# A change to a kernel

A Trainium2 kernel in raw Bass for eight cores. Each change is traced through the code before it is run; then its result is given, and at the end why.

## The inputs

From the reference program:

~~~python
D_MODEL = 1024
BATCH = 8
SEQ = 4096
DEPTH = 1
HEAD_DIM = 64
A_HEADS = D_MODEL // (2 * HEAD_DIM)
A_KV_HEADS = max(1, A_HEADS // 4)
A_WINDOW = 128
B_HEADS = D_MODEL // (2 * HEAD_DIM)
B_PATTERNS = ((128, 1), (512, 4), (2048, 16))
BLOCK = 128
ROPE_THETA = 10000.0
EPS = 1e-6
NEG = -1e30
A_WIDTH = A_HEADS * HEAD_DIM
A_KV_WIDTH = A_KV_HEADS * HEAD_DIM
B_WIDTH = B_HEADS * HEAD_DIM
MIX_WIDTH = A_WIDTH + B_WIDTH
IN_SPLITS = (A_WIDTH, A_KV_WIDTH, A_KV_WIDTH, A_WIDTH, B_WIDTH, B_WIDTH, B_WIDTH, B_WIDTH)
IN_WIDTH = sum(IN_SPLITS)
def setup_inputs(seed: int = 0) -> dict:
    key = jax.random.key(seed)
    ks = jax.random.split(key, 10)
    f32 = jnp.float32
    x = jax.random.normal(ks[0], (BATCH, SEQ, D_MODEL), f32)
    norm_gain = 1.0 + 0.1 * jax.random.normal(ks[1], (DEPTH, D_MODEL), f32)
    w_in = jax.random.normal(ks[2], (DEPTH, D_MODEL, IN_WIDTH), f32) * D_MODEL ** -0.5
    q_norm_a = 1.0 + 0.1 * jax.random.normal(ks[3], (DEPTH, HEAD_DIM), f32)
    k_norm_a = 1.0 + 0.1 * jax.random.normal(ks[4], (DEPTH, HEAD_DIM), f32)
    sinks_a = 0.5 * jax.random.normal(ks[5], (DEPTH, A_HEADS), f32)
    q_norm_b = 1.0 + 0.1 * jax.random.normal(ks[6], (DEPTH, HEAD_DIM), f32)
    k_norm_b = 1.0 + 0.1 * jax.random.normal(ks[7], (DEPTH, HEAD_DIM), f32)
    w_out = jax.random.normal(ks[8], (DEPTH, MIX_WIDTH, D_MODEL), f32) * MIX_WIDTH ** -0.5
    return {"x": x, "norm_gain": norm_gain, "w_in": w_in,
            "q_norm_a": q_norm_a, "k_norm_a": k_norm_a, "sinks_a": sinks_a,
            "q_norm_b": q_norm_b, "k_norm_b": k_norm_b, "w_out": w_out}
~~~

## The kernel

This version passes the check below. Parts that the changes do not touch are left out, as marked.

~~~python
import math
import numpy as np
import ml_dtypes
import concourse.bass as bass
import concourse.mybir as mybir
from collections import namedtuple
from contextlib import ExitStack
from concourse.bass_utils import run_bass_kernel_spmd
F32 = mybir.dt.float32
BF16 = mybir.dt.bfloat16
AF = mybir.ActivationFunctionType
ALU = mybir.AluOpType
S = 4096
D = 1024
E_IN = 3328
NCORES = 8
EPS = 1e-6
TB = 512
NTB = S // TB
NR, NA, NJJ = 4, 4, 32
C_QA, C_KA, C_VA, C_GA, C_QB, C_KB, C_VB, C_GB = 0, 512, 640, 768, 1280, 1792, 2304, 2816
QK = ([(C_QA + 128 * i, 0, "q", i) for i in range(4)] + [(C_KA, 1, "k", 0)]
      + [(C_QB + 128 * i, 2, "q", 4 + i) for i in range(4)]
      + [(C_KB + 128 * i, 3, "k", 1 + i) for i in range(4)])
NQK = len(QK)
GATE = [C_GA + 128 * i for i in range(4)] + [C_GB + 128 * i for i in range(4)]
# ... lines 27 to 45 stand in the diff
    sinT = dt("sinT", [128, S], F32, "ExternalInput")
    masks = dt("masks", [NMASK, 128, 2, 512], BF16, "ExternalInput")
    ident = dt("ident", [128, 128], BF16, "ExternalInput")
    bones = dt("bones", [128, 128], BF16, "ExternalInput")
    rmat = dt("rmat", [128, 128], BF16, "ExternalInput")
    out = dt("out", [S, D], F32, "ExternalOutput")
    QTs = dt("QTs", [8, 128, S], BF16, "Internal")
    KTs = dt("KTs", [5, 128, S], BF16, "Internal")
    GTs = dt("GTs", [8, 128, S], BF16, "Internal")
    Vs = dt("Vs", [S, 5, 128], BF16, "Internal")
    MTs = dt("MTs", [8, 128, S], BF16, "Internal")
    with ExitStack() as ctx:
        sem = lambda n: ctx.enter_context(nc.semaphore(n))
        sems = lambda n, k: [sem(f"{n}{i}") for i in range(k)]
# ... lines 60 to 66 stand in the diff
                                   Vs=Vs, MTs=MTs))
        output(nc, sem, sems, dict(x=x, MTs=MTs, out=out), wo16, d_wo)
    return nc
def project(nc, sem, sems, T, ident_sb, wo16, d_wo, d_const):
    with ExitStack() as c1:
# ... lines 72 to 120 stand in the diff
                e.wait_ge(s_vb, n * 4 + i + 1)
            elif kind == "va":
                e.wait_ge(s_va, n * 4 + i + 1)
            else:
                e.wait_ge(s_g16, n * 8 + i + 1)
        def tensor(e):
            def transposes(k):
                e.wait_ge(s_xs16, k + 1)
                if k == 0:
                    e.wait_ge(d_const, 5 * 16)
                if k >= 1:
                    e.wait_ge(s_xsT, k)
                for c in range(8):
                    i = e.transpose(out=tr_ps[:, c, :], in_=xs16[k % 4][:, c * 128:(c + 1) * 128], identity=ident_sb[:])
                i.then_inc(s_tr, 1)
            def project_fm(n, g, col):
# ... lines 137 to 143 stand in the diff
                i.then_inc(s_pj, 1)
            def norm_and_rotate(k):
                e.wait_ge(s_sq, k + 1)
                if k >= 2:
                    e.wait_ge(s_lnv, k - 1)
                e.matmul(ms_ps[k % 2][:], lhsT=bones_sb[:], rhs=sq16[k % NCH][:], start=True, stop=True).then_inc(s_ms, 1)
                e.wait_ge(s_qc, k + 1)
# ... lines 151 to 199 stand in the diff
                    e.wait_ge(d_const, 5 * 16)
                if k >= NCH:
                    e.wait_ge(s_ms, k - NCH + 1)
                e.activation(out=sq16[cs][:], in_=pj_ps[g % NPJ][:], func=AF.Square).then_inc(s_sq, 1)
                if k >= NCH:
                    e.wait_ge(s_rot, k - NCH + 1)
                gc = QK[i][1]
                e.activation(out=qc16[cs][:], in_=pj_ps[g % NPJ][:], func=AF.Identity,
                             scale=gv[:, gc:gc + 1]).then_inc(s_qc, 1)
            def inverse_norm(n, i):
                k = chain(n, i)
# ... lines 211 to 257 stand in the diff
                    e.wait_ge(d_cs[n % 2], 32 * (n // 2 + 1))
                if k >= NCH:
                    e.wait_ge(s_tc, k - NCH + 1)
                e.scalar_tensor_tensor(out=ta[cs][:], in0=pj_ps[g % NPJ][:], scalar=gv[:, gc:gc + 1], in1=cosb[n % 2][:],
                                       op0=ALU.mult, op1=ALU.mult).then_inc(s_ta, 1)
                e.wait_ge(s_rot, k + 1)
                e.tensor_tensor(out=tb[cs][:], in0=rot_ps[k % 2][:], in1=sinb[n % 2][:], op=ALU.mult).then_inc(s_tb, 1)
            def normalise(n, i):
# ... lines 266 to 367 stand in the diff
            block.vector(vector)
            block.gpsimd(gpsimd)
            block.sync(sync)
M_A1, M_B1, M_B4, M_B4F, M_B16, M_B16F = range(6)
NMASK = 6
LAG = 3
NWIN, NU = 2, 16
Job = namedtuple("Job", "u w c dil n r half mask col0 group first last")
Group = namedtuple("Group", "u w c kind n r last fin")
def make_jobs():
    jobs, groups = [], []
    for u in range(NU):
        w, c = u // 8, u % 8
        plans = []
        if c >= 4:
            for r in range(NR):
                plans.append(("res", 0, r, [(16, 0, r, h, M_B16, 0) for h in range(2)] if w else [(16, 0, r, 0, M_B16F, 0)]))
        for n in range(4 * w, 4 * w + 4):
            m1 = M_A1 if c < 4 else M_B1
            work = [(1, n, 0, h, m1, 128 if n == 0 and h == 0 else 0) for h in range(2)]
            if c >= 4:
                work += [(4, n, 0, h, M_B4, 0) for h in range(2)] if n else [(4, n, 0, 0, M_B4F, 0)]
            plans.append(("tok", n, 0, work))
        for kind, n, r, work in plans:
            for i, (dil, jn, jr, half, mask, col0) in enumerate(work):
                jobs.append(Job(u, w, c, dil, jn, jr, half, mask, col0, len(groups), i == 0, i == len(work) - 1))
            fin = sum(g.kind == "tok" for g in groups)
            groups.append(Group(u, w, c, kind, n, r, len(jobs) - 1, fin))
    return jobs, groups
JOBS, GROUPS_OUT = make_jobs()
NJ = len(JOBS)
ENDS = {g.last: i for i, g in enumerate(GROUPS_OUT)}
NFIN = sum(g.kind == "tok" for g in GROUPS_OUT)
UEND = [1 + max(k for k, j in enumerate(JOBS) if j.u == u) for u in range(NU)]
FEND = [4 * (u + 1) for u in range(NU)]
def attend(nc, sem, sems, T):
    with ExitStack() as c2:
        sb = lambda n, s, d: c2.enter_context(nc.sbuf_tensor(n, s, d))
        ps = lambda n, s, d: c2.enter_context(nc.psum_tensor(n, s, d))
        NP, W = 6, S // NWIN
# ... lines 408 to 418 left out
        tot = [sb(f"tot{i}", [128, 2, TB], F32) for i in range(2)]
        Rt = [sb(f"Rt{i}", [128, TB], F32) for i in range(2)]
        M1 = [sb(f"M1_{i}", [128, TB], F32) for i in range(2)]
        Mx = [sb(f"Mx{i}", [128, TB], BF16) for i in range(2)]
        st_ps = [ps(f"st_ps{i}", [128, 2, 512], F32) for i in range(2)]
        ol_ps = [ps(f"ol_ps{i}", [128, 2, 512], F32) for i in range(2)]
        d_c2 = sem("d_c2")
        d_q, d_k, d_g, d_mx = sems("d_q", 2), sems("d_k", 2), sems("d_g", 2), sems("d_mx", 2)
        d_v1, d_v4, d_v16 = sems("d_v1", 2), sems("d_v4", 2), sems("d_v16", 2)
        s_sink, s_ones = sem("s_sink"), sem("s_ones")
        s_st, s_exp, s_mask, s_pv = sem("s_st"), sem("s_exp"), sem("s_mask"), sem("s_pv")
        s_read = sem("s_read")
        s_ln, s_rec, s_m1, s_mg = sem("s_ln"), sem("s_rec"), sem("s_m1"), sem("s_mg")
        def b_groups(g):
            return sum(G.c >= 4 for G in GROUPS_OUT[:g])
# ... lines 434 to 440 left out
        def tensor(e):
            def scores(k):
                J = JOBS[k]
                sl, st = J.u % 2, st_ps[k % 2]
                if k == 0 or JOBS[k - 1].u != J.u:
                    e.wait_ge(d_k[sl], 16 * sum(2 if v % 8 < 4 else 1 for v in range(sl, J.u + 1, 2)))
# ... lines 447 to 449 left out
                tokens = lambda t: t.rearrange("p (n q j) -> p n q j", q=16, j=NJJ)
                quarter = lambda t: t.rearrange("p (n r i) -> p n r i", r=NR, i=128)
                def qk(t0, queries, col, width):
                    for h in range(2):
                        p = slice(64 * h, 64 * h + 64)
                        i = e.matmul(st[:, h, col:col + width], lhsT=Kc[sl][p, t0:t0 + 127 * J.dil + 1:J.dil],
# ... lines 456 to 458 left out
                if J.dil == 1:
                    def run(kb, qb, m, col):
                        return qk(TB * J.n + 128 * kb, lambda t: tokens(t)[:, nq, :, 8 * qb:8 * (qb + m)], col, 128 * m)
# ... lines 462 to 466 left out
                elif J.dil == 4:
                    def res(n, r, col):
                        return qk(TB * n + r, lambda t: quarter(t)[:, nq, r, :], col, 128)
                    if J.mask == M_B4F:
                        for r in range(NR):
# ... lines 472 to 487 left out
            def values(k):
# ... lines 489 to 492 left out
                if J.dil == 16 and first_of_unit:
                    e.wait_ge(d_v16[sl], 256 * sum(v % 8 >= 4 for v in range(sl, J.u + 1, 2)))
                if J.dil == 1 and J.half == 0 and J.n == 4 * J.w:
                    e.wait_ge(d_v1[sl], 16 * (J.u // 2 + 1))
                if J.dil == 4 and J.half == 0 and J.n == 4 * J.w:
                    e.wait_ge(d_v4[sl], 64 * sum(v % 8 >= 4 for v in range(sl, J.u + 1, 2)))
# ... lines 499 to 556 left out
        def scalar(e):
            e.wait_ge(d_c2, 32)
            e.activation(out=sinkb[:], in_=sinkb[:], func=AF.Exp).then_inc(s_sink, 1)
            e.wait_ge(s_sink, 1)
            def exponentials(k):
# ... lines 562 to 565 left out
                e.activation(out=Pb[k % NP][:, :, J.col0:], in_=st_ps[k % 2][:, :, J.col0:], func=AF.Exp).then_inc(s_exp, 1)
            def reciprocal(g):
                G = GROUPS_OUT[g]
# ... lines 569 to 571 left out
                if G.c < 4:
                    e.wait_ge(s_pv, G.last + 1)
                    e.activation(out=Rt[f % 2][:], in_=ol_ps[g % 2][:, 1, :], func=AF.Ln,
                                 bias=sinkb[:, G.c:G.c + 1]).then_inc(s_ln, 1)
                else:
                    e.wait_ge(s_read, b_groups(g + 1))
                    e.activation(out=Rt[f % 2][:], in_=tot[f % 2][:, 1, :], func=AF.Ln).then_inc(s_ln, 1)
                e.wait_ge(s_ln, f + 1)
                e.activation(out=Rt[f % 2][:], in_=Rt[f % 2][:], func=AF.Exp, scale=-1.0).then_inc(s_rec, 1)
# ... lines 581 to 589 left out
        def vector(e):
            def mask(k):
# ... lines 592 to 595 left out
                e.tensor_tensor(out=Pb[k % NP][:, :, J.col0:], in0=Pb[k % NP][:, :, J.col0:],
                                in1=mask_sb[:, J.mask, :, J.col0:], op=ALU.mult).then_inc(s_mask, 1)
            def keep_residues(g):
                G = GROUPS_OUT[g]
# ... lines 600 to 602 left out
                dst = acc[G.u % 2][:].rearrange("p t (n r i) -> p t n r i", r=NR, i=128)[:, :, :, G.r, :]
                src = ol_ps[g % 2][:].rearrange("p t (n i) -> p t n i", i=128)
                e.tensor_copy(out=dst, in_=src).then_inc(s_read, 1)
            def add_residues(g):
                G = GROUPS_OUT[g]
# ... lines 608 to 612 left out
                e.tensor_tensor(out=tot[f % 2][:], in0=ol_ps[g % 2][:], in1=acc[G.u % 2][:, :, TB * nq:TB * nq + TB],
                                op=ALU.add).then_inc(s_read, 1)
            def divide(g):
                G = GROUPS_OUT[g]
# ... lines 617 to 621 left out
                e.tensor_tensor(out=M1[f % 2][:], in0=num, in1=Rt[f % 2][:], op=ALU.mult).then_inc(s_m1, 1)
# ... lines 623 to 636 left out
        def gpsimd(e):
            e.memset(ones_sb[:], 1.0).then_inc(s_ones, 1)
            for G in GROUPS_OUT:
# ... lines 640 to 646 left out
                e.tensor_tensor(out=Mx[b][:], in0=M1[b][:], in1=Gc[G.u % 2][:, TB * nq:TB * nq + TB], op=ALU.mult).then_inc(s_mg, 1)
                e.wait_ge(s_mg, f + 1)
                e.dma_start(out=T["MTs"][G.c][:, TB * G.n:TB * G.n + TB], in_=Mx[b][:]).then_inc(d_mx[b], 16)
            for b in range(2):
                e.wait_ge(d_mx[b], 16 * (NFIN // 2))
        def sync(e):
            e.dma_start(out=mask_sb[:], in_=T["masks"].rearrange("m p h f -> p m h f")).then_inc(d_c2, 16)
            e.dma_start(out=sinkb[:], in_=T["sinks_rep"]).then_inc(d_c2, 16)
            def load_keys_and_queries(u):
# ... lines 656 to 658 left out
                k0 = 0 if w == 0 or c >= 4 else W - TB
                ks = slice(k0, W * (w + 1))
                if c < 4:
                    src = T["KTs"][0][64 * (c // 2):64 * (c // 2) + 64, ks]
                    e.dma_start(out=Kc[sl][0:64, ks], in_=src).then_inc(d_k[sl], 16)
                    e.dma_start(out=Kc[sl][64:128, ks], in_=src).then_inc(d_k[sl], 16)
                else:
                    e.dma_start(out=Kc[sl][:, ks], in_=T["KTs"][c - 3][:, ks]).then_inc(d_k[sl], 16)
                e.dma_start(out=Qc[sl][:], in_=T["QTs"][c][:, W * w:W * w + W]).then_inc(d_q[sl], 16)
            def load_values(u):
# ... lines 669 to 677 left out
                e.dma_start(out=V1[sl][:, 17 - n1:, :],
                            in_=T["Vs"][t1:W * (w + 1), m, :].rearrange("(b i) e -> i b e", i=128)).then_inc(d_v1[sl], 16)
# ... lines 680 to 684 left out
            def load_gates(u):
                if u >= 2:
                    e.wait_ge(s_mg, FEND[u - 2])
                e.dma_start(out=Gc[u % 2][:], in_=T["GTs"][u % 8][:, W * (u // 8):W * (u // 8) + W]).then_inc(d_g[u % 2], 16)
# ... lines 689 to 698 left out
def output(nc, sem, sems, T, wo16, d_wo):
    with ExitStack() as c3:
        sb = lambda n, s, d: c3.enter_context(nc.sbuf_tensor(n, s, d))
        NX, NT = 4, 4 * NTB
        mt = [sb(f"mt{i}", [128, 8, TB], BF16) for i in range(2)]
        x3 = [sb(f"x3_{i}", [128, D], F32) for i in range(NX)]
        o3 = [sb(f"o3_{i}", [128, D], F32) for i in range(NX)]
        op_ps = [c3.enter_context(nc.psum_tensor(f"op_ps{i}", [128, D], F32)) for i in range(3)]
        d_mt, d_x3, d_o3 = sems("d_mt", 2), sems("d_x3", NX), sems("d_o3", NX)
        s_op, s_o3 = sem("s_op"), sem("s_o3")
        def tensor(e):
            e.wait_ge(d_wo, 16)
            for k in range(NT):
# ... lines 712 to 715 left out
                for half in range(2):
                    for cc in range(8):
                        i = e.matmul(pb[:, 512 * half:512 * half + 512], lhsT=mt[n % 2][:, cc, j * 128:(j + 1) * 128],
                                     rhs=wo16[:, cc, 512 * half:512 * half + 512], start=(cc == 0), stop=(cc == 7))
                i.then_inc(s_op, 1)
        def vector(e):
            for k in range(NT):
# ... lines 723 to 726 left out
                e.tensor_tensor(out=o3[k % NX][:], in0=op_ps[k % 3][:], in1=x3[k % NX][:], op=ALU.add).then_inc(s_o3, 1)
        def scalar(e):
            ov = T["out"].rearrange("(n j a r) d -> n r a j d", j=NJJ, a=NA, r=NR)
            for k in range(NT):
                e.wait_ge(s_o3, k + 1)
                for a in range(NA):
# ... lines 733 to 735 left out
        def sync(e):
            xv = T["x"].rearrange("(n j a r) d -> n r a j d", j=NJJ, a=NA, r=NR)
            mt_view = T["MTs"].rearrange("c p t -> p c t")
            def load_mt(n):
                if n >= 2:
                    e.wait_ge(s_op, 4 * (n - 1))
                e.dma_start(out=mt[n % 2][:], in_=mt_view[:, :, n * TB:(n + 1) * TB]).then_inc(d_mt[n % 2], 16)
            def load_x(k):
                if k >= NX:
                    e.wait_ge(s_o3, k - NX + 1)
                for a in range(NA):
                    e.dma_start(out=x3[k % NX][32 * a:32 * a + 32, :], in_=xv[k // 4][k % 4][a]).then_inc(d_x3[k % NX], 16)
            load_mt(0)
            for k in range(NX):
                load_x(k)
            for n in range(NTB):
                if n + 1 < NTB:
                    load_mt(n + 1)
                for j in range(4):
                    k = n * 4 + j
                    if k + NX < NT:
                        load_x(k + NX)
# ... lines 758 to 763 left out
def token_order():
    n, r, a, j = np.meshgrid(np.arange(NTB), np.arange(NR), np.arange(NA), np.arange(NJJ), indexing="ij")
    return (TB * n + 16 * j + 4 * a + r).reshape(-1)
def _consts():
    half = 32
    inv = (np.float32(10000.0) ** (-np.arange(half, dtype=np.float32) / np.float32(half))).astype(np.float32)
    pos = token_order().astype(np.float32)
    ang = (pos[:, None] * inv[None, :]).astype(np.float32)
    cos = np.cos(ang.astype(np.float64)).astype(np.float32)
    sin = np.sin(ang.astype(np.float64)).astype(np.float32)
    idx = np.arange(128) % 32
    cosT = np.ascontiguousarray(cos[:, idx].T)
    sinT = np.ascontiguousarray(sin[:, idx].T)
    bf = ml_dtypes.bfloat16
    tok = token_order().reshape(NTB, NR * NA, NJJ)
    runs = lambda n, b, m=1: tok[n, :, 8 * b:8 * (b + m)].reshape(-1)
    keys = lambda t0, dil=1: t0 + dil * np.arange(128)
    def seen(k, q, dil, reach):
        d = q[None, :] - k[:, None]
        return ((d >= 0) & (d <= reach * dil) & (d % dil == 0)).astype(np.float32)
    def row(reach):
        return np.concatenate([seen(keys(384), runs(1, 0), 1, reach), seen(keys(512), runs(1, 0, 2), 1, reach),
                               seen(keys(640), runs(1, 1), 1, reach)], axis=1)
    q4, q16 = tok[1].reshape(NR, -1)[0], tok[4:8, 0].reshape(-1)
    prev4, diag4 = seen(keys(0, 4), q4, 4, 128), seen(keys(512, 4), q4, 4, 128)
    prev16, diag16 = seen(keys(0, 16), q16, 16, 128), seen(keys(2048, 16), q16, 16, 128)
    tiles = {M_A1: row(127), M_B1: row(128), M_B4: np.concatenate([prev4, diag4] * 2, axis=1),
             M_B4F: np.concatenate([diag4] * 4, axis=1), M_B16: np.concatenate([prev16, diag16] * 2, axis=1),
             M_B16F: np.concatenate([diag16] * 4, axis=1)}
    masks = np.stack([np.stack([tiles[i], tiles[i]], axis=1) for i in range(NMASK)]).astype(bf)
    ident = np.eye(128, dtype=np.float32).astype(bf)
    head = np.arange(128) // 64
    bones = ((head[:, None] == head[None, :]).astype(np.float32) / 64.0).astype(bf)
    rmat = np.zeros((128, 128), np.float32)
    for do in range(128):
        h, d = do // 64, do % 64
        if d < 32:
            rmat[h * 64 + d + 32, do] = -1.0
        else:
            rmat[h * 64 + d - 32, do] = 1.0
    rmat = rmat.astype(bf)
    return dict(cosT=cosT, sinT=sinT, masks=masks, ident=ident, bones=bones, rmat=rmat)
def kernel(x, norm_gain, w_in, q_norm_a, k_norm_a, sinks_a, q_norm_b, k_norm_b, w_out):
    x = np.asarray(x, dtype=np.float32)
    if "nc" not in _NC_CACHE:
        _NC_CACHE["nc"] = build_nc()
# ... lines 810 to 820 stand in the diff
    return np.stack([np.asarray(r["out"], dtype=np.float32) for r in res.results], axis=0)
~~~

## The check

Each version is built for the chip and then run in the instruction-level simulator with its race detector on. The run must end, and the outputs must be finite and agree with the reference within bounds. A version can fail by a data race, a semaphore race, a deadlock, NaN or inf, wrong values, a read of memory that it has not written, or a refusal by the build. The simulator fills memory that was never written with NaN and refuses most reads of bytes that still belong to an earlier tile.

## Change 1, to the kernel above

~~~diff
--- before.py
+++ after.py
@@ -27,19 +27,26 @@
 WBLOCKS = [(0, 512), (512, 1024), (1280, 1792), (1792, 2304), (2304, 2816), (1024, 1280), (2816, 3328)]
 def wblock(col):
     return next(i for i, (a, b) in enumerate(WBLOCKS) if a <= col < b)
-GROUPS = [("qk", i) for i in range(NQK)]
-for _j in range(4):
-    GROUPS += [("vb", _j), ("va", _j)]
-GROUPS += [("gate", i) for i in range(8)]
-NG = len(GROUPS)
-XPREP_AT = {1: 0, 4: 1, 7: 2, 10: 3}
+V_AFTER = {2: 0, 5: 1, 8: 2, 12: 3}
+GROUPS = []
+for _n in range(NTB):
+    for _i in range(NQK):
+        GROUPS.append((_n, "qk", _i))
+        if _n and _i in V_AFTER:
+            GROUPS += [(_n, "vb", V_AFTER[_i]), (_n, "va", V_AFTER[_i])]
+    if _n == 0:
+        for _j in range(4):
+            GROUPS += [(_n, "vb", _j), (_n, "va", _j)]
+    GROUPS += [(_n, "gate", _i) for _i in range(8)]
+NG = len(GROUPS) // NTB
+LAST_V = [0] + [3] * (NTB - 1)
 def build_nc():
     nc = bass.Bass("TRN2", target_bir_lowering=False)
     dt = lambda name, shape, dtype, kind: nc.dram_tensor(name, shape, dtype, kind=kind).ap()
     x = dt("x", [S, D], F32, "ExternalInput")
     w_in = dt("w_in", [D, E_IN], F32, "ExternalInput")
     w_out = dt("w_out", [D, D], F32, "ExternalInput")
-    gain_b = dt("gain_b", [128, D], F32, "ExternalInput")
+    gain_pc = dt("gain_pc", [128, 8], F32, "ExternalInput")
     gvec = dt("gvec", [128, 4], F32, "ExternalInput")
     sinks_rep = dt("sinks_rep", [128, 4], F32, "ExternalInput")
     cosT = dt("cosT", [128, S], F32, "ExternalInput")
@@ -60,7 +67,7 @@
         ident_sb = ctx.enter_context(nc.sbuf_tensor("ident_sb", [128, 128], BF16))
         wo16 = ctx.enter_context(nc.sbuf_tensor("wo16", [128, 8, D], BF16))
         d_wo, d_const = sem("d_wo"), sem("d_const")
-        project(nc, sem, sems, dict(x=x, w_in=w_in, w_out=w_out, gain_b=gain_b, gvec=gvec, cosT=cosT, sinT=sinT,
+        project(nc, sem, sems, dict(x=x, w_in=w_in, w_out=w_out, gain_pc=gain_pc, gvec=gvec, cosT=cosT, sinT=sinT,
                                     ident=ident, bones=bones, rmat=rmat, QTs=QTs, KTs=KTs, GTs=GTs, Vs=Vs),
                 ident_sb, wo16, d_wo, d_const)
         attend(nc, sem, sems, dict(masks=masks, sinks_rep=sinks_rep, QTs=QTs, KTs=KTs, GTs=GTs,
@@ -72,49 +79,59 @@
         sb = lambda n, s, d: c1.enter_context(nc.sbuf_tensor(n, s, d))
         ps = lambda n, s, d: c1.enter_context(nc.psum_tensor(n, s, d))
         w16 = sb("w16", [128, 8, E_IN], BF16)
-        gainb = sb("gainb", [128, D], F32)
+        gain_sb = sb("gain_sb", [128, 8], F32)
         gv = sb("gv", [128, 4], F32)
         bones_sb = sb("bones_sb", [128, 128], BF16)
         rmat_sb = sb("rmat_sb", [128, 128], BF16)
-        NXT, NCH, NST, NPJ = 4, 4, 4, 3
+        NXT, NCH, NST, NPJ, NWS, NKP = 4, 4, 4, 3, 3, 2
+        wst = [sb(f"wst{i}", [128, 4, 512], F32) for i in range(NWS)]
         xt = [sb(f"xt{i}", [128, D], F32) for i in range(NXT)]
         xs16 = [sb(f"xs16_{i}", [128, D], BF16) for i in range(4)]
         junk16 = sb("junk16", [128, D], BF16)
         ss = sb("ss", [128, 32], F32)
-        lnss = sb("lnss", [128, 32], F32)
         rstd = sb("rstd", [128, 32], F32)
         xsT = [sb(f"xsT{i}", [128, 8, TB], BF16) for i in range(2)]
         cosb = [sb(f"cosb{i}", [128, TB], F32) for i in range(2)]
         sinb = [sb(f"sinb{i}", [128, TB], F32) for i in range(2)]
         sq16 = [sb(f"sq16_{i}", [128, TB], BF16) for i in range(NCH)]
         qc16 = [sb(f"qc16_{i}", [128, TB], BF16) for i in range(NCH)]
-        lnv = [sb(f"lnv{i}", [128, TB], F32) for i in range(NCH)]
         rinv = [sb(f"rinv{i}", [128, TB], F32) for i in range(NCH)]
         ta = [sb(f"ta{i}", [128, TB], F32) for i in range(NCH)]
         tb = [sb(f"tb{i}", [128, TB], F32) for i in range(NCH)]
         tc = [sb(f"tc{i}", [128, TB], F32) for i in range(NCH)]
         o16 = [sb(f"o16_{i}", [128, TB], BF16) for i in range(NST)]
+        kp16 = [sb(f"kp16_{i}", [128, TB], BF16) for i in range(NKP)]
         g16 = [sb(f"g16_{i}", [128, TB], BF16) for i in range(NST)]
         vst = [sb(f"vst{i}", [128, 5, 128], BF16) for i in range(2)]
         tr_ps = ps("tr_ps", [128, 8, 128], BF16)
         pj_ps = [ps(f"pj_ps{i}", [128, TB], F32) for i in range(NPJ)]
         ms_ps = [ps(f"ms_ps{i}", [128, TB], F32) for i in range(2)]
         rot_ps = [ps(f"rot_ps{i}", [128, TB], F32) for i in range(2)]
-        d_w = sems("d_w", 7)
+        d_ws = sems("d_ws", NWS)
         d_xt, d_cs = sems("d_xt", NXT), sems("d_cs", 2)
-        d_o16, d_g16, d_vst = sems("d_o16", NST), sems("d_g16", NST), sems("d_vst", 2)
-        s_ss, s_lnss, s_rstd, s_xs16 = sem("s_ss"), sem("s_lnss"), sem("s_rstd"), sem("s_xs16")
+        d_o16, d_kp, d_g16, d_vst = sems("d_o16", NST), sems("d_kp", NKP), sems("d_g16", NST), sems("d_vst", 2)
+        s_w = sem("s_w")
+        s_ss, s_ln, s_rs, s_xs16 = sem("s_ss"), sem("s_lnss"), sem("s_rstd"), sem("s_xs16")
         s_tr, s_xsT = sem("s_tr"), sem("s_xsT")
         s_pj, s_ms, s_rot = sem("s_pj"), sem("s_ms"), sem("s_rot")
         s_sq, s_qc, s_lnv, s_rinv = sem("s_sq"), sem("s_qc"), sem("s_lnv"), sem("s_rinv")
-        s_ta, s_tb, s_tc, s_o16 = sem("s_ta"), sem("s_tb"), sem("s_tc"), sem("s_o16")
+        s_ta, s_tb, s_tc, s_o16, s_kp = sem("s_ta"), sem("s_tb"), sem("s_tc"), sem("s_o16"), sem("s_kp")
         s_g16, s_vb, s_va = sem("s_g16"), sem("s_vb"), sem("s_va")
         def chain(n, i):
             return n * NQK + i
+        is_q = lambda k: QK[k % NQK][2] == "q"
+        qs_of_slot = lambda k: sum(is_q(x) for x in range(k % NST, k + 1, NST))
+        ks_upto = lambda k: sum(not is_q(x) for x in range(k + 1))
+        def wait_o16_free(e, k):
+            if k >= NST:
+                if is_q(k - NST):
+                    e.wait_ge(d_o16[k % NST], 16 * qs_of_slot(k - NST))
+                else:
+                    e.wait_ge(s_kp, ks_upto(k - NST))
         def wait_pj_free(e, g):
             if g < NPJ:
                 return
-            n, (kind, i) = (g - NPJ) // NG, GROUPS[(g - NPJ) % NG]
+            n, kind, i = GROUPS[g - NPJ]
             if kind == "qk":
                 e.wait_ge(s_ta, chain(n, i) + 1)
             elif kind == "vb":
@@ -137,7 +154,7 @@
                 wait_pj_free(e, g)
                 e.wait_ge(s_xsT, 4 * n + 4)
                 if n == 0:
-                    e.wait_ge(d_w[wblock(col)], 16)
+                    e.wait_ge(s_w, 2 * wblock(col) + 2)
                 for dc in range(8):
                     i = e.matmul(pj_ps[g % NPJ][:], lhsT=w16[:, dc, col:col + 128], rhs=xsT[n % 2][:, dc, :],
                                  start=(dc == 0), stop=(dc == 7))
@@ -151,49 +168,50 @@
                 if k >= 2:
                     e.wait_ge(s_tb, k - 1)
                 e.matmul(rot_ps[k % 2][:], lhsT=rmat_sb[:], rhs=qc16[k % NCH][:], start=True, stop=True).then_inc(s_rot, 1)
-            def project_v(n, j):
-                g = n * NG + NQK + 2 * j
-                for g, col, w in ((g, C_VB, 512), (g + 1, C_VA, 128)):
-                    wait_pj_free(e, g)
-                    if n == 0:
-                        e.wait_ge(d_w[wblock(col)], 16)
-                    for dc in range(8):
-                        i = e.matmul(pj_ps[g % NPJ][:, 0:w], lhsT=xsT[n % 2][:, dc, j * 128:(j + 1) * 128],
-                                     rhs=w16[:, dc, col:col + w], start=(dc == 0), stop=(dc == 7))
-                    i.then_inc(s_pj, 1)
+            def project_v(n, g, j, col, w):
+                wait_pj_free(e, g)
+                if n == 0:
+                    e.wait_ge(s_w, 2 * wblock(col) + 2)
+                for dc in range(8):
+                    i = e.matmul(pj_ps[g % NPJ][:, 0:w], lhsT=xsT[n % 2][:, dc, j * 128:(j + 1) * 128],
+                                 rhs=w16[:, dc, col:col + w], start=(dc == 0), stop=(dc == 7))
+                i.then_inc(s_pj, 1)
             for j in range(4):
                 transposes(j)
-            for n in range(NTB):
-                for i in range(NQK):
-                    project_fm(n, n * NG + i, QK[i][0])
+            for g, (n, kind, i) in enumerate(GROUPS):
+                if kind == "qk":
+                    project_fm(n, g, QK[i][0])
                     if i >= 1:
                         norm_and_rotate(chain(n, i - 1))
-                project_v(n, 0)
-                norm_and_rotate(chain(n, NQK - 1))
-                for j in range(1, 4):
-                    project_v(n, j)
-                for gi in range(8):
-                    project_fm(n, n * NG + NQK + 8 + gi, GATE[gi])
-                    if n + 1 < NTB and gi < 4:
-                        transposes(4 * (n + 1) + gi)
+                elif kind == "vb":
+                    project_v(n, g, i, C_VB, 512)
+                elif kind == "va":
+                    project_v(n, g, i, C_VA, 128)
+                    if i == LAST_V[n]:
+                        norm_and_rotate(chain(n, NQK - 1))
+                else:
+                    project_fm(n, g, GATE[i])
+                    if n + 1 < NTB and i < 4:
+                        transposes(4 * (n + 1) + i)
         def scalar(e):
-            def rms(k):
+            def squares(k):
                 e.wait_ge(d_xt[k % NXT], 64 * (k // NXT + 1))
                 if k >= 1:
                     e.wait_ge(s_ss, k)
                 e.activation(out=junk16[:], in_=xt[k % NXT][:], func=AF.Square, accum_out=ss[:, k:k + 1]).then_inc(s_ss, 1)
-                e.wait_ge(s_ss, k + 1)
-                e.activation(out=lnss[:, k:k + 1], in_=ss[:, k:k + 1], func=AF.Ln, scale=1.0 / D, bias=EPS).then_inc(s_lnss, 1)
-                e.wait_ge(s_lnss, k + 1)
-                e.activation(out=rstd[:, k:k + 1], in_=lnss[:, k:k + 1], func=AF.Exp, scale=-0.5).then_inc(s_rstd, 1)
+            def rms(k0, k1):
+                e.wait_ge(s_ss, k1)
+                e.activation(out=rstd[:, k0:k1], in_=ss[:, k0:k1], func=AF.Ln, scale=1.0 / D, bias=EPS).then_inc(s_ln, k1 - k0)
+                e.wait_ge(s_ln, k1)
+                e.activation(out=rstd[:, k0:k1], in_=rstd[:, k0:k1], func=AF.Exp, scale=-0.5).then_inc(s_rs, k1 - k0)
             def evict_xT(k):
                 e.wait_ge(s_tr, k + 1)
                 n, j = k // 4, k % 4
                 if n >= 2 and j == 0:
                     e.wait_ge(s_pj, (n - 1) * NG)
                 e.activation(out=xsT[n % 2][:, :, j * 128:(j + 1) * 128], in_=tr_ps[:], func=AF.Copy).then_inc(s_xsT, 1)
-            def square_and_copy(n, i):
-                k, g = chain(n, i), n * NG + i
+            def square_and_copy(n, g, i):
+                k = chain(n, i)
                 cs = k % NCH
                 e.wait_ge(s_pj, g + 1)
                 if k == 0:
@@ -211,47 +229,59 @@
                 cs = k % NCH
                 e.wait_ge(s_ms, k + 1)
                 if k >= NCH:
-                    e.wait_ge(s_rinv, k - NCH + 1)
-                e.activation(out=lnv[cs][:], in_=ms_ps[k % 2][:], func=AF.Ln, bias=EPS).then_inc(s_lnv, 1)
+                    e.wait_ge(s_o16, k - NCH + 1)
+                e.activation(out=rinv[cs][:], in_=ms_ps[k % 2][:], func=AF.Ln, bias=EPS).then_inc(s_lnv, 1)
                 e.wait_ge(s_lnv, k + 1)
-                if k >= NCH:
-                    e.wait_ge(s_o16, k - NCH + 1)
-                e.activation(out=rinv[cs][:], in_=lnv[cs][:], func=AF.Exp, scale=-0.5,
+                e.activation(out=rinv[cs][:], in_=rinv[cs][:], func=AF.Exp, scale=-0.5,
                              bias=(-math.log(8.0) if QK[i][2] == "q" else 0.0)).then_inc(s_rinv, 1)
-            def gate(n, gi):
-                g, s = n * NG + NQK + 8 + gi, gi % NST
+            def gate(n, g, gi):
+                s = gi % NST
                 e.wait_ge(s_pj, g + 1)
                 if n * 8 + gi >= NST:
                     e.wait_ge(d_g16[s], 16 * ((n * 8 + gi) // NST))
                 e.activation(out=g16[s][:], in_=pj_ps[g % NPJ][:], func=AF.Silu).then_inc(s_g16, 1)
             for j in range(4):
-                rms(j)
+                squares(j)
+                rms(j, j + 1)
             for j in range(4):
                 evict_xT(j)
-            for n in range(NTB):
-                for i in range(NQK):
-                    square_and_copy(n, i)
+            for j in range(4, 8):
+                squares(j)
+            for g, (n, kind, i) in enumerate(GROUPS):
+                if kind == "qk":
+                    if i == 0 and n + 1 < NTB:
+                        rms(4 * (n + 1), 4 * (n + 2))
+                    square_and_copy(n, g, i)
                     if i >= 2:
                         inverse_norm(n, i - 2)
-                    if n + 1 < NTB and i in XPREP_AT:
-                        rms(4 * (n + 1) + XPREP_AT[i])
-                inverse_norm(n, NQK - 2)
-                inverse_norm(n, NQK - 1)
-                for gi in range(8):
-                    gate(n, gi)
-                    if n + 1 < NTB and gi < 4:
-                        evict_xT(4 * (n + 1) + gi)
+                elif kind == "gate":
+                    if i == 0:
+                        inverse_norm(n, NQK - 2)
+                        inverse_norm(n, NQK - 1)
+                    gate(n, g, i)
+                    if n + 1 < NTB and i < 4:
+                        evict_xT(4 * (n + 1) + i)
+                    if n + 2 < NTB and i >= 4:
+                        squares(4 * (n + 2) + i - 4)
         def vector(e):
+            def scale_weights(h):
+                c0, c1_ = WBLOCKS[h // 2]
+                if h == 0:
+                    e.wait_ge(d_const, 5 * 16)
+                e.wait_ge(d_ws[h % NWS], 16 * (h // NWS + 1))
+                for x in range(4):
+                    dc = 4 * (h % 2) + x
+                    i = e.tensor_scalar(out=w16[:, dc, c0:c1_], in0=wst[h % NWS][:, x, 0:c1_ - c0],
+                                        scalar1=gain_sb[:, dc:dc + 1], scalar2=None, op0=ALU.mult)
+                i.then_inc(s_w, 1)
             def scale_x(k):
-                e.wait_ge(s_rstd, k + 1)
-                if k == 0:
-                    e.wait_ge(d_const, 5 * 16)
+                e.wait_ge(s_rs, k + 1)
                 if k >= 4:
                     e.wait_ge(s_tr, k - 3)
-                e.scalar_tensor_tensor(out=xs16[k % 4][:], in0=xt[k % NXT][:], scalar=rstd[:, k:k + 1], in1=gainb[:],
-                                       op0=ALU.mult, op1=ALU.mult).then_inc(s_xs16, 1)
-            def rotate(n, i):
-                k, g = chain(n, i), n * NG + i
+                e.tensor_scalar(out=xs16[k % 4][:], in0=xt[k % NXT][:], scalar1=rstd[:, k:k + 1], scalar2=None,
+                                op0=ALU.mult).then_inc(s_xs16, 1)
+            def rotate(n, g, i):
+                k = chain(n, i)
                 cs, gc = k % NCH, QK[i][1]
                 e.wait_ge(s_qc, k + 1)
                 if i == 0:
@@ -266,102 +296,145 @@
                 k = chain(n, i)
                 e.wait_ge(s_tc, k + 1)
                 e.wait_ge(s_rinv, k + 1)
-                if k >= NST:
-                    e.wait_ge(d_o16[k % NST], 16 * (k // NST))
-                if QK[i][2] == "q":
-                    e.tensor_tensor(out=o16[k % NST][:], in0=tc[k % NCH][:], in1=rinv[k % NCH][:],
-                                    op=ALU.mult).then_inc(s_o16, 1)
-                else:
-                    to = o16[k % NST][:].rearrange("p (j a r) -> p r a j", a=NA, r=NR)
-                    src = lambda t: t.rearrange("p (r a j) -> p r a j", a=NA, r=NR)
-                    e.tensor_tensor(out=to, in0=src(tc[k % NCH][:]), in1=src(rinv[k % NCH][:]),
-                                    op=ALU.mult).then_inc(s_o16, 1)
-            def copy_v(n, j):
-                k, g = n * 4 + j, n * NG + NQK + 2 * j
+                wait_o16_free(e, k)
+                e.tensor_tensor(out=o16[k % NST][:], in0=tc[k % NCH][:], in1=rinv[k % NCH][:],
+                                op=ALU.mult).then_inc(s_o16, 1)
+            def copy_vb(n, g, j):
+                k = n * 4 + j
                 e.wait_ge(s_pj, g + 1)
                 if k >= 2:
-                    e.wait_ge(d_vst[k % 2], 64 * (k // 2))
+                    e.wait_ge(d_vst[k % 2], 16 * (k // 2))
                 e.tensor_copy(out=vst[k % 2][:, 1:5, :], in_=pj_ps[g % NPJ][:].rearrange("p (m e) -> p m e", m=4)).then_inc(s_vb, 1)
-                e.wait_ge(s_pj, g + 2)
-                e.tensor_copy(out=vst[k % 2][:, 0, :], in_=pj_ps[(g + 1) % NPJ][:, 0:128]).then_inc(s_va, 1)
+            def copy_va(n, g, j):
+                e.wait_ge(s_pj, g + 1)
+                e.tensor_copy(out=vst[j % 2][:, 0, :], in_=pj_ps[g % NPJ][:, 0:128]).then_inc(s_va, 1)
             for j in range(4):
                 scale_x(j)
-            for n in range(NTB):
-                for i in range(NQK):
-                    if i >= 1:
-                        rotate(n, i - 1)
+            for h in range(4):
+                scale_weights(h)
+            weights_at = {3: (4, 5), 6: (6, 7), 9: (8, 9), 11: (10, 11, 12, 13)}
+            for g, (n, kind, i) in enumerate(GROUPS):
+                if kind == "qk":
+                    if i < NQK - 1:
+                        rotate(n, g, i)
                     if i >= 2:
                         normalise(n, i - 2)
-                    if n + 1 < NTB and i in XPREP_AT:
-                        scale_x(4 * (n + 1) + XPREP_AT[i])
-                copy_v(n, 0)
-                rotate(n, NQK - 1)
-                copy_v(n, 1)
-                normalise(n, NQK - 2)
-                copy_v(n, 2)
-                normalise(n, NQK - 1)
-                copy_v(n, 3)
+                    if n == 0:
+                        for h in weights_at.get(i, ()):
+                            scale_weights(h)
+                    if n + 1 < NTB and i in (1, 3, 5, 7):
+                        scale_x(4 * (n + 1) + i // 2)
+                elif kind == "vb":
+                    copy_vb(n, g, i)
+                elif kind == "va":
+                    copy_va(n, g, i)
+                    if i == LAST_V[n]:
+                        rotate(n, GROUPS.index((n, "qk", NQK - 1)), NQK - 1)
+                        normalise(n, NQK - 2)
+                elif i == 0:
+                    normalise(n, NQK - 1)
         def gpsimd(e):
             w_view = T["w_in"].rearrange("(c p) e -> p c e", p=128)
-            for bi, (c0, c1_) in enumerate(WBLOCKS):
-                e.dma_start(out=w16[:, :, c0:c1_], in_=w_view[:, :, c0:c1_]).then_inc(d_w[bi], 16)
-            e.dma_start(out=wo16[:], in_=T["w_out"].rearrange("(c p) e -> p c e", p=128)).then_inc(d_wo, 16)
-            for k in range(NTB * NQK):
+            def load_weights(h):
+                c0, c1_ = WBLOCKS[h // 2]
+                if h >= NWS:
+                    e.wait_ge(s_w, h - NWS + 1)
+                e.dma_start(out=wst[h % NWS][:, :, 0:c1_ - c0], in_=w_view[:, 4 * (h % 2):4 * (h % 2) + 4, c0:c1_]).then_inc(d_ws[h % NWS], 16)
+            def add(k):
                 cs = k % NCH
                 e.wait_ge(s_ta, k + 1)
                 e.wait_ge(s_tb, k + 1)
                 if k >= NCH:
                     e.wait_ge(s_o16, k - NCH + 1)
                 e.tensor_tensor(out=tc[cs][:], in0=ta[cs][:], in1=tb[cs][:], op=ALU.add).then_inc(s_tc, 1)
+            def to_token_order(k):
+                x = ks_upto(k) - 1
+                e.wait_ge(s_o16, k + 1)
+                if x >= NKP:
+                    e.wait_ge(d_kp[x % NKP], 16 * (x // NKP))
+                e.tensor_copy(out=kp16[x % NKP][:].rearrange("p (j a r) -> p r a j", a=NA, r=NR),
+                              in_=o16[k % NST][:].rearrange("p (r a j) -> p r a j", a=NA, r=NR)).then_inc(s_kp, 1)
+            e.wait_ge(d_xt[3], 64)
+            for h in range(7):
+                load_weights(h)
+            weights_at = {3: (7, 8), 6: (9, 10), 9: (11, 12), 11: (13,)}
+            for k in range(NTB * NQK):
+                add(k)
+                for h in weights_at.get(k, ()):
+                    load_weights(h)
+                i = k % NQK
+                for x in range(k - 3, k + 1) if i == NQK - 1 else (k - 3,):
+                    if i >= 3 and not is_q(x):
+                        to_token_order(x)
+                if k == NQK:
+                    e.dma_start(out=wo16[:], in_=T["w_out"].rearrange("(c p) e -> p c e", p=128)).then_inc(d_wo, 16)
         def sync(e):
-            for dst, src in ((ident_sb, "ident"), (gainb, "gain_b"), (gv, "gvec"), (bones_sb, "bones"), (rmat_sb, "rmat")):
-                e.dma_start(out=dst[:], in_=T[src]).then_inc(d_const, 16)
             xv = T["x"].rearrange("(n j a r) d -> n r a j d", j=NJJ, a=NA, r=NR)
-            def load(n):
-                for j in range(4):
-                    k = n * 4 + j
-                    if k >= NXT:
-                        e.wait_ge(s_xs16, k - NXT + 1)
-                    for a in range(NA):
-                        e.dma_start(out=xt[k % NXT][32 * a:32 * a + 32, :], in_=xv[n][j][a]).then_inc(d_xt[k % NXT], 16)
-                    if j == 0:
-                        if n >= 2:
-                            e.wait_ge(s_tb, (n - 1) * NQK)
-                        e.dma_start(out=cosb[n % 2][:], in_=T["cosT"][:, n * TB:(n + 1) * TB]).then_inc(d_cs[n % 2], 16)
-                        e.dma_start(out=sinb[n % 2][:], in_=T["sinT"][:, n * TB:(n + 1) * TB]).then_inc(d_cs[n % 2], 16)
+            vv = T["Vs"].rearrange("(n j a r) m e -> n r a j m e", j=NJJ, a=NA, r=NR)
+            def load_x(k):
+                if k >= NXT:
+                    e.wait_ge(s_xs16, k - NXT + 1)
+                for a in range(NA):
+                    e.dma_start(out=xt[k % NXT][32 * a:32 * a + 32, :], in_=xv[k // 4][k % 4][a]).then_inc(d_xt[k % NXT], 16)
+            def load_tables(n):
+                if n >= 2:
+                    e.wait_ge(s_tb, (n - 1) * NQK)
+                e.dma_start(out=cosb[n % 2][:], in_=T["cosT"][:, n * TB:(n + 1) * TB]).then_inc(d_cs[n % 2], 16)
+                e.dma_start(out=sinb[n % 2][:], in_=T["sinT"][:, n * TB:(n + 1) * TB]).then_inc(d_cs[n % 2], 16)
             def store_qk(n, i):
                 k = chain(n, i)
-                dst = (T["QTs"] if QK[i][2] == "q" else T["KTs"])[QK[i][3]]
-                e.wait_ge(s_o16, k + 1)
-                e.dma_start(out=dst[:, n * TB:(n + 1) * TB], in_=o16[k % NST][:]).then_inc(d_o16[k % NST], 16)
-            vv = T["Vs"].rearrange("(n j a r) m e -> n r a j m e", j=NJJ, a=NA, r=NR)
+                cols = slice(n * TB, (n + 1) * TB)
+                if is_q(k):
+                    e.wait_ge(s_o16, k + 1)
+                    e.dma_start(out=T["QTs"][QK[i][3]][:, cols], in_=o16[k % NST][:]).then_inc(d_o16[k % NST], 16)
+                else:
+                    x = ks_upto(k) - 1
+                    e.wait_ge(s_kp, x + 1)
+                    e.dma_start(out=T["KTs"][QK[i][3]][:, cols], in_=kp16[x % NKP][:]).then_inc(d_kp[x % NKP], 16)
             def store_v(n, j):
                 k = n * 4 + j
                 e.wait_ge(s_vb, k + 1)
                 e.wait_ge(s_va, k + 1)
-                for a in range(NA):
-                    e.dma_start(out=vv[n][j][a], in_=vst[k % 2][32 * a:32 * a + 32]).then_inc(d_vst[k % 2], 16)
-            load(0)
-            for n in range(NTB):
-                if n + 1 < NTB:
-                    load(n + 1)
-                for i in range(NQK - 2):
-                    store_qk(n, i)
-                store_v(n, 0)
-                store_v(n, 1)
-                store_qk(n, NQK - 2)
-                store_v(n, 2)
-                store_qk(n, NQK - 1)
-                store_v(n, 3)
-                for gi in range(8):
-                    s = gi % NST
-                    e.wait_ge(s_g16, n * 8 + gi + 1)
-                    e.dma_start(out=T["GTs"][gi][:, n * TB:(n + 1) * TB], in_=g16[s][:]).then_inc(d_g16[s], 16)
+                e.dma_start(out=vv[n][j], in_=vst[k % 2][:]).then_inc(d_vst[k % 2], 16)
+            def store_gate(n, gi):
+                s = gi % NST
+                e.wait_ge(s_g16, n * 8 + gi + 1)
+                e.dma_start(out=T["GTs"][gi][:, n * TB:(n + 1) * TB], in_=g16[s][:]).then_inc(d_g16[s], 16)
+            for k in range(4):
+                load_x(k)
+            for dst, src in ((ident_sb, "ident"), (gain_sb, "gain_pc"), (gv, "gvec"), (bones_sb, "bones"), (rmat_sb, "rmat")):
+                e.dma_start(out=dst[:], in_=T[src]).then_inc(d_const, 16)
+            load_tables(0)
+            for k in range(4, 8):
+                load_x(k)
+            for n, kind, i in GROUPS:
+                if kind == "qk":
+                    if i == 0 and n + 1 < NTB:
+                        load_tables(n + 1)
+                    if i >= 4:
+                        store_qk(n, i - 4)
+                    if n + 2 < NTB and i in (3, 5, 7, 9):
+                        load_x(4 * (n + 2) + (i - 3) // 2)
+                elif kind == "va":
+                    store_v(n, i)
+                elif kind == "gate":
+                    if i == 0:
+                        for x in range(NQK - 4, NQK - 1):
+                            store_qk(n, x)
+                    if i == 1:
+                        store_qk(n, NQK - 1)
+                    if i >= 1:
+                        store_gate(n, i - 1)
+                    if i == 7:
+                        store_gate(n, 7)
+            nks = ks_upto(NTB * NQK - 1)
             for s in range(NST):
-                e.wait_ge(d_o16[s], 16 * (NTB * NQK // NST))
+                e.wait_ge(d_o16[s], 16 * sum(is_q(x) for x in range(s, NTB * NQK, NST)))
                 e.wait_ge(d_g16[s], 16 * (NTB * 8 // NST))
+            for s in range(NKP):
+                e.wait_ge(d_kp[s], 16 * ((nks - s + NKP - 1) // NKP))
             for s in range(2):
-                e.wait_ge(d_vst[s], 64 * NTB * 2)
+                e.wait_ge(d_vst[s], 16 * NTB * 2)
         with nc.Block() as block:
             block.tensor(tensor)
             block.scalar(scalar)
@@ -810,11 +883,11 @@
     nc = _NC_CACHE["nc"]
     cst = _consts()
     f32 = lambda a: np.ascontiguousarray(np.asarray(a, dtype=np.float32))
-    gain_b = np.ascontiguousarray(np.broadcast_to(f32(norm_gain).reshape(1, D), (128, D)))
+    gain_pc = np.ascontiguousarray(f32(norm_gain).reshape(8, 128).T)
     gvec = np.stack([np.tile(f32(q_norm_a).reshape(64), 2), np.tile(f32(k_norm_a).reshape(64), 2),
                      np.tile(f32(q_norm_b).reshape(64), 2), np.tile(f32(k_norm_b).reshape(64), 2)], axis=1)
     sinks_rep = np.ascontiguousarray(np.repeat(f32(sinks_a).reshape(4, 2).T, 64, axis=0))
-    common = dict(w_in=f32(w_in).reshape(D, E_IN), w_out=f32(w_out).reshape(D, D), gain_b=gain_b,
+    common = dict(w_in=f32(w_in).reshape(D, E_IN), w_out=f32(w_out).reshape(D, D), gain_pc=gain_pc,
                   gvec=np.ascontiguousarray(gvec), sinks_rep=sinks_rep, **cst)
     in_maps = [dict(x=np.ascontiguousarray(x[i]), **common) for i in range(NCORES)]
     res = run_bass_kernel_spmd(nc, in_maps, core_ids=list(range(NCORES)))
~~~

### Trace

1. Hunks in order.
   - GROUPS becomes one flat list of (n, kind, i). gain_b is replaced by gain_pc.
   - Buffers: wst (3), gain_sb and kp16 (2) are new. lnss, lnv and gainb go. Semaphores d_ws, s_w, d_kp and s_kp are new, and d_w goes.
   - Helpers is_q, qs_of_slot, ks_upto and wait_o16_free are added, and wait_pj_free is re-indexed.
   - tensor: weight waits move to s_w, and V is interleaved.
   - scalar: squares and rms are split, rms is batched, and rinv is computed in place.
   - vector: scale_weights is added, scale_x becomes tensor_scalar, and normalise writes plain o16.
   - gpsimd: staged weight loads, and to_token_order into kp16.
   - sync: reordered, with one DMA per V block.
   - host: gain_pc.

2. Group count. Each n holds 13 + 8 + 8 = 29 groups, so NG = 232 // 8 = 29. evict_xT's `s_pj >= (n-1)*NG` still means that every group of n-2 is done. For n >= 1 the order is qk0-2, vb0, va0, qk3-5, vb1, va1, qk6-8, vb2, va2, qk9-12, vb3, va3, gates.

3. SBUF bytes per partition. w16 53248, wst 24576, xt 16384, xs16 8192, junk 2048, xsT 16384, cos and sin 8192, sq and qc 8192, rinv/ta/tb/tc 32768, o16 4096, kp16 2048, g16 4096, vst 2560, wo16 16384, small ones about 1100. The total is near 200300, under the Trainium skill's (SBUF page) about 208 KiB. PSUM stays at 8 banks.

4. Can the weight pipeline lock? gpsimd waits `d_xt[3] >= 64`, which load_x(3) meets alone, because load_x(7) waits for s_xs16 >= 4.
   - h0-2 load freely, and h3-6 need s_w 1-4. vector runs scale_weights(0..3) before the loop, so these complete before add(0).
   - vector at i=3 scales 4 and 5 (s_w=6). gpsimd at k=3 loads 7 and 8 (needs 5 and 6). vector at i=6 scales 6 and 7 (s_w=8), and gpsimd k=6 loads 9 and 10 (needs 7 and 8). vector i=9 scales 8 and 9, and gpsimd k=9 loads 11 and 12 (needs 9 and 10). vector i=11 scales 10-13; load 13 at k=11 needs s_w >= 11, which scaling 10 gives.
   - tensor: i=5 wants s_w >= 6. vector's i=3 work before it needs rot(3), issued after project i=4, which wants only 4. i=9 wants 8, and rotate(6) needs only project 7. V wants 10, needing project 10. Gates want up to 14, needing project 12. There is no cycle.

5. Does s_w cover all four pieces of a half? `i.then_inc(s_w, 1)` sits on the last of four tensor_scalars. The Trainium skill (PSUM page) states that VectorE's queue is strict FIFO, so the last piece finishes behind the others. Both slots and values agree: wst[h%3] is refilled at `s_w >= h-2`, and d_ws[h%3] is waited at 16*(h//3+1) with one DMA outstanding.

6. x path. squares(4..7) follow evict_xT(0..3); load_x(4) needs only scale_x(0). rms(4,8) at n=0, i=0 waits s_ss >= 8, writes rstd 4:8, adds 4, waits s_ln >= 8, then exponentiates in place and raises s_rs to 8. scale_x(4..7) come at vector i=1,3,5,7. sync's load_x(8..11) at i=3,5,7,9 need s_xs16 5..8, each produced earlier. squares(8) at gate 4 feeds rms(8,12). The last rms is (28,32) at n=6. xt is overwritten only after scale_x, which itself waits on the squares through s_rs.

7. In-place rinv. Ln(k) writes rinv[k%4] after `s_o16 >= k-3`, which is normalise(k-4), the slot's last reader. ms_ps is released by s_lnv as before. Exp waits s_lnv >= k+1. The old s_rinv wait guarded lnv, which no longer exists.

8. o16 and kp16. QK indices 4 and 9-12 are keys. normalise(8) waits s_kp >= 1, met by to_token_order(4) at k=7, which needs normalise(4) at vector i=6. normalise(13) waits s_kp >= ks_upto(9) = 2. For a query predecessor, normalise(5) waits d_o16[1] >= 16, from store 1 at sync i=5. normalise(9) waits for store 5 at i=9. The mixed slots count queries only, and a key use between them is closed by s_kp.
   At k=12 gpsimd copies 9..12 as x=1..4. x=3 waits d_kp[1] >= 16, which is store 9 at sync gate 0; x=4 waits d_kp[0] >= 32, store 10 there too. sync reaches gate 0 once V is copied, and copy_va(3) does not need s_kp past 1. The copy of 12 needs normalise(12) at vector gate 0, fed by scalar's inverse_norm at gate 0. It closes. In total 40 keys give 20 per kp slot: (40-s+1)//2 = 20.

9. V interleave, n=1. vb0 needs ta of qk0, va0 ta of qk1, qk3 ta of qk2. rotate writes ta before it waits s_rot, so rot(2), issued after qk3, is no cycle. qk4 needs copy_vb(0), which follows rotate(2); rot(2) is issued before qk4. At the end gate 0 needs ta(12): rotate(12) follows copy_va(3). For n=0 vb1 needs ta(12) too, and rotate(12) follows va0, with tensor's norm_and_rotate(12) also there. normalise(11) there takes rinv(11) from scalar, which skips V groups and runs it before its first gate. Both orders move on.

10. vst. copy_vb waits d_vst[k%2] >= 16*(k//2); one store per block now, so the units match; copy_va uses j%2, equal to k%2 because 4n is even. End: 16 stores per slot, 16*16 = 16*NTB*2.

11. Is `e.dma_start(out=vv[n][j], in_=vst[k % 2][:])` legal? out is [4, 32, 5, 128] and in_ is [128, 5, 128]. Counts are equal (81920), row-major order maps partition 32a+j to (a, j), the same as the removed loop. Merged, the HBM side has three dims (4, 32, 640), and the SBUF side takes partitions from its leading dim. Whether the builder demands identical shapes is not printed, and the Trainium skill does not say. This is the one open point.

12. Operands. tensor_scalar takes fp32 [128,1] scalars; gpsimd's copies are SBUF to SBUF with four dims. gain_pc[p, c] = gain[128c+p] matches `(c p) e`, so folding gain into the weights is the same product. Keys land in token order in kp16 as before. A compute increment of 4 only changes the amount added.

13. Phase end. sync drains d_o16 (queries per slot), d_kp, d_g16 and d_vst; wo16 is outside the phase's buffers and waited by d_wo.

14. Weighing. The counts, slots and cross-engine orders all close. The riskiest new access is normalise's overwrite of o16 while gpsimd still reads a key there, closed by `e.wait_ge(s_kp, ks_upto(k - NST))`. The remaining doubt is a build refusal over the V store's unequal shapes. The forecast is a pass.

Verdict before the run: it passes the check (chance of passing: 71 in 100).

### Result

The version passed the check. It also gave the right result on a Trainium2 chip.

## Why change 1 passed

A near version deadlocked:

~~~text
DeadlockException: Deadlock detected!
simulate(): machine quiescent with 5 timeline(s) still parked — deadlock:
  Core 0: DVE waits for PE, PE waits for DVE.
  Core 0: DVE is stuck at I-4885 (EventSemaphore, just before kernel.py:293): s_rot (Sem132) is 12 and must be >= 13. PE I-379 (Matmult, kernel.py:169) would add 1, but comes 55 instructions after I-324, where PE is stuck; 91 more instructions would add to it.
  Core 0: PE is stuck at I-324 (EventSemaphore, just before kernel.py:175): s_vb (Sem143) is 0 and must be >= 1. DVE I-4896 (TensorCopy, kernel.py:306) would add 1, but comes 11 instructions after I-4885, where DVE is stuck; 31 more instructions would add to it.
[cut]
~~~

From that version to this one (the hunks that bear on the fault; 2 others are left out):

~~~diff
--- before.py
+++ after.py
@@ -40,4 +40,5 @@
     GROUPS += [(_n, "gate", _i) for _i in range(8)]
 NG = len(GROUPS) // NTB
+LAST_V = [0] + [3] * (NTB - 1)
 def build_nc():
     nc = bass.Bass("TRN2", target_bir_lowering=False)
@@ -315,5 +316,6 @@
             for g, (n, kind, i) in enumerate(GROUPS):
                 if kind == "qk":
-                    rotate(n, g, i)
+                    if i < NQK - 1:
+                        rotate(n, g, i)
                     if i >= 2:
                         normalise(n, i - 2)
@@ -356,11 +359,12 @@
                 load_weights(h)
             weights_at = {3: (7, 8), 6: (9, 10), 9: (11, 12), 11: (13,)}
-            for k in range(NTB * NQK + 3):
-                if k < NTB * NQK:
-                    add(k)
+            for k in range(NTB * NQK):
+                add(k)
                 for h in weights_at.get(k, ()):
                     load_weights(h)
-                if k >= 3 and not is_q(k - 3):
-                    to_token_order(k - 3)
+                i = k % NQK
+                for x in range(k - 3, k + 1) if i == NQK - 1 else (k - 3,):
+                    if i >= 3 and not is_q(x):
+                        to_token_order(x)
                 if k == NQK:
                     e.dma_start(out=wo16[:], in_=T["w_out"].rearrange("(c p) e -> p c e", p=128)).then_inc(d_wo, 16)
~~~

The place most easily broken is block 0, where all the V groups follow qk12. PE has three pj_ps slots, and `n, kind, i = GROUPS[g - NPJ]` ties group 16 (va1) to copy_vb(0), counted by s_vb.

In the near version vector rotates chain 12 before any V copy. Its PE lines are not printed, but the message puts that rotation 55 instructions past PE's stuck wait, which fits five V groups of ten instructions each (va1 to va3) and the five instructions before the rotation. The message fits: DVE has s_rot 12 and needs 13; PE has s_vb 0 and needs 1. Each needed increment stands behind the other engine's stuck wait. That rule comes from the code and the message.

`LAST_V = [0] + [3] * (NTB - 1)` moves both sides: PE runs `norm_and_rotate(chain(n, NQK - 1))` right after va0 (group 14), and vector copies vb0 and va0 before rotate(12). Group 15 needs only ta(12), which rotate(12) raises before its s_rot wait.

The near version likely held a second cycle (not run): key 10 reached `to_token_order` only after add(13), sync waited for it before storing gate 0, and scalar's gate 4 waited on that store before the squares of chain 13, which add(13) needs (sync and scalar taken as in the passing version). The passing loop converts keys 9 to 12 at k = 12: `for x in range(k - 3, k + 1) if i == NQK - 1 else (k - 3,)`.

The trace in hindsight. The forecast was right. Step 9 decided it: "rotate(12) follows va0, with tensor's norm_and_rotate(12) also there". It named vb1's need of ta(12) but not va1's need of copy_vb(0), the exact wait on which the near version stuck. Step 8 closed the key copies of 9 to 12 at k = 12.

Step 5 stretches its page: strict FIFO is stated for the queue, and that the last piece completes last is inferred from it.

Step 11's open doubt, the V store's [4, 32, 5, 128] against [128, 5, 128], is settled: the build took it and the values were right, in the simulator and on the chip.

To carry over. When groups sharing a few PSUM slots are reordered, check on each engine that work waiting for a later matmul does not stand before the copy that frees a slot which an earlier matmul needs, with the first block traced separately if its order differs.
